# A change to a kernel

A Trainium2 kernel in Tile. Each change is traced through the code before it is run; then its result is given, and at the end why.

## The inputs

From the reference program:

~~~python
D_MODEL = 1024
BATCH = 1
SEQ = 256
DEPTH = 2
GRID_W = 64
D_MIX = D_MODEL
GROUP_W = D_MIX // 4
HEAD_DIM = 64
CONV_A_WIDTH = 31
GQA_HEADS = GROUP_W // HEAD_DIM
GQA_KV_HEADS = 2
CHUNK = 128
SGU_GROUPS = GROUP_W // HEAD_DIM
SGU_GROUP_DIM = GROUP_W // SGU_GROUPS
MLA_HEADS = GROUP_W // HEAD_DIM
MLA_Q_LORA = 3 * D_MODEL // 16
MLA_KV_LORA = D_MODEL // 8
MLA_NOPE = 64
MLA_ROPE = 32
MLA_V = GROUP_W // MLA_HEADS
Q_BLOCK = 128
ROPE_THETA = 10000.0
D_FF = 2816
FFN_CONV_WIDTH = 3
DEEPNORM_ALPHA = (2 * DEPTH) ** 0.25
DEEPNORM_BETA = (8 * DEPTH) ** -0.25
LN_EPS = 1e-5
RMS_EPS = 1e-6
SPLIT_SIZES = (2 * GROUP_W,
               GQA_HEADS * HEAD_DIM,
               GQA_KV_HEADS * HEAD_DIM,
               GQA_KV_HEADS * HEAD_DIM,
               2 * GROUP_W,
               MLA_Q_LORA,
               MLA_KV_LORA,
               MLA_ROPE)
D_IN_PROJ = sum(SPLIT_SIZES)
FFN_RESIDUAL = 0.5
SSD_HEADS = 16
SSD_HEAD_DIM = 64
SSD_GROUPS = 2
BLOCK = 128
def setup_inputs(seed=0):
    out = dict(first_inputs(seed))
    for name, value in second_inputs(seed + 1).items():
        if name != "x":
            out[name + "_2"] = value
    return out
def setup_inputs(seed=0):
    import zlib
    import numpy as np
    out = dict(_drawn_inputs(seed))
    spreads = {}
    factors = {'conv_a_b': 6.826,
     'ln_a_g': 8.0,
     'ln_a_b': 8.0,
     'qk_norm_q': 8.0,
     'qk_norm_k': 8.0,
     'sgu_ln_g': 8.0,
     'sgu_ln_b': 8.0,
     'sgu_b': 8.0,
     'mla_q_norm': 8.0,
     'mla_kv_norm': 8.0,
     'ffn_conv_b': 5.047,
     'mem_norm_2': 7.318,
     'mem_knorm_2': 8.0,
     'ssd_conv_b_2': 3.876,
     'attn_bqkv_2': 4.558,
     'attn_qnorm_2': 7.924,
     'attn_knorm_2': 8.0,
     'attn_sinks_2': 117.503,
     'attn_bo_2': 4.145,
     'xattn_norm_2': 8.0,
     'xattn_qnorm_2': 8.0}
    for name, (base, spread) in spreads.items():
        noise = np.random.default_rng([zlib.crc32(name.encode()), seed]).standard_normal(out[name].shape)
        drawn = base * np.exp(spread * noise) if base else spread * noise
        out[name] = __import__('jax').numpy.asarray(drawn.astype(out[name].dtype))
    for name, factor in factors.items():
        out[name] = (out[name] * factor).astype(out[name].dtype)
    return out
~~~

## The kernel

This version passes the check below. Parts that the changes do not touch are left out, as marked.

~~~python
import math
from contextlib import ExitStack
import numpy as np
import concourse.bass as bass
import concourse.tile as tile
from concourse import mybir
F32 = mybir.dt.float32
F32R = mybir.dt.float32r
AF = mybir.ActivationFunctionType
ALU = mybir.AluOpType
AX = mybir.AxisListType
PSUM = bass.MemoryType.PSUM
P = 128
T = 256
D = 1024
DFF = 2816
NBLK = DFF // P
ALPHA = 4 ** 0.25
LN_EPS = 1e-5
# ... lines 20 to 26 stand in the diff
SWA = "q2 q0 q3 q4 a0 q1 a2 a1 q5 a3 a4 o0 a6 a7 a5 o2 o3 o4 o5 o7 o6 o1"
XA = "q2 Q2 q0 Q0 t2 q1 Q1 t0 q3 s2 t1 Q3 s0 T2 s1 b2 t3 T0 c2 s3 b0 T1 o4 b1 c0 T3 o6 b3 c1 o0 c3 o1 o2 o3 o5 o7"
LATE_RMS, LATE_LN, LATE_BOTH = (10600, 10600), (12400, 0), (18500, 1)
HIGH = 48
XOFF = (48, 48, 0, 48, 0, 0, 48, 48, 0, 0, 48, 48, 0)
WIN_A, WIN_D, WIN_Q, WIN_SV, WIN_U = 0, 4096, 6912, 11008, 13056
BR1 = dict(g6=(0, 384), gcq=(384, 576), gckv=(576, 704), svg=(704, 960), svb=(960, 1216))
BR1_N = 1216
BR_SSD = dict(dtb=(0, 16), alog=(16, 32), dsk=(32, 48))
BR_SWA = dict(gq=(0, 64), gk=(64, 128), sink=(128, 144))
CK = dict(ident=(0, 128), triu=(128, 256), neg=(256, 384), cb=(384, 512), sb=(512, 640),
          cd=(640, 704), sd=(704, 768), corr=(768, 832))
# ... lines 39 to 47 left out
class Kern:
    def __init__(self, tc, ctx, a, out):
# ... lines 50 to 54 left out
        self.wraw = sb("wraw", 3)
        self.whi = sb("whi", 4)
        self.wlo = sb("wlo", 4)
        self.wk = sb("wk", 2)
        self.ps = ctx.enter_context(tc.tile_pool(name="ps", bufs=2, space=PSUM))
# ... lines 60 to 63 left out
        for t in range(2):
            x = self.cp.tile([P, D], F32, name=f"x{t}")
            nc.sync.dma_start(out=x, in_=a["x"][t * P:(t + 1) * P, :])
            self.x.append(x)
# ... lines 68 to 76 left out
    def c(self, n, lo=0, hi=None):
        s, e = CK[n]
        return self.ck[:, s + lo:(e if hi is None else s + hi)]
    def p1(self, n, i):
        s, e = PP[n]
        return self.pp[:, s + i:s + i + 1]
    def bank(self, tag, shape, bufs=None):
        return self.ps.tile(shape, F32, name=tag, tag=tag, bufs=bufs or {"acc": 4, "up": 2, "tr": 2}[tag])
    def load(self, src, n, cut=CUT):
        nc = self.nc
        k = src.shape[0]
        r = self.wraw.tile([P, 2048], F32, name="wr", tag="wr")[:k, :n]
        nc.sync.dma_start(out=r, in_=src)
        h = self.whi.tile([P, 2048 + 64], F32R, name="wh", tag="wh")[:k, HIGH:HIGH + n]
        l = self.wlo.tile([P, 2048], F32R, name="wl", tag="wl")[:k, :n]
        for c in range(0, n, cut):
            s = slice(c, min(n, c + cut))
# ... lines 94 to 96 left out
    def shifted(self, pool, k, name, bufs=1, by=HIGH):
# ... lines 98 to 105 left out
    def defer(self, key, cols, fn):
        if cols:
            self.pending.append([key, cols, fn])
        else:
            fn()
    def settle(self, key):
        for p in [p for p in self.pending if p[0] == key]:
            self.pending.remove(p)
            with self.tc.issue_after(self.last):
                p[2]()
    def passed(self, cols):
# ... lines 117 to 119 left out
        for p in due:
            self.pending.remove(p)
            with self.tc.issue_after(self.last):
                self.fence = p[2](), 30
    def product(self, *args, **kw):
        if self.fence is None:
            m = self.nc.tensor.matmul(*args, **kw)
        else:
            ins, n = self.fence
            self.fence = (ins, n - 1) if n > 1 else None
            with self.tc.issue_after(ins):
                m = self.nc.tensor.matmul(*args, **kw)
        self.last = m.ins
        return m
    def mm3(self, out, sh, sl, mh, ml, first, last):
# ... lines 135 to 137 left out
        mm(out, sl, mh, start=False, stop=last)
        self.passed(3 * math.prod(mh.shape[1:]))
    def mmb(self, out, t, wp, c0, c1, part=range(8)):
        self.settle(("x", t))
        xh, xl = self.xT
        s = slice(t * P, (t + 1) * P)
# ... lines 144 to 164 left out
    def rstd(self, ss, n, scale, eps):
# ... lines 166 to 168 left out
        nc.vector.tensor_scalar(out=v, in0=ss, scalar1=scale, scalar2=eps, op0=ALU.mult, op1=ALU.add)
        nc.gpsimd.tensor_tensor(out=r, in0=v, in1=self.mh[:, 0:1].to_broadcast([P, n]), op=ALU.pow)
        return r
    def gain(self, src, pool=None):
        g = (pool or self.wk).tile([P, D], F32, name="gb", tag="gb", bufs=2)
        self.nc.sync.dma_start(out=g, in_=src.to_broadcast([P, D]))
# ... lines 175 to 191 left out
    def transposes(self, src, n, dst_h, dst_l, w=P, rows=P):
        pt = self.bank("tr", [P, 4, P])
        for k in range(n):
            last = self.nc.tensor.transpose(pt[:w, k, :], src[:, k * w:(k + 1) * w], self.ident)
        self.split(pt[:w, :n, :], dst_h, dst_l)
        return last.ins
    def to_xT(self, src, n, t):
        s = slice(t * P, (t + 1) * P)
        return self.transposes(src, 4, self.xT[0][:, n * 4:n * 4 + 4, s], self.xT[1][:, n * 4:n * 4 + 4, s])
    def norm_ln(self, t, g, b, xT=True, late=(0, 0)):
        nc, x = self.nc, self.x[t]
        m, r = self.ln_stats(x, D)
        for n in range(2):
            s = slice(n * 512, (n + 1) * 512)
            nc.vector.scalar_tensor_tensor(out=x[:, s], in0=x[:, s], scalar=m, in1=g[:, s], op0=ALU.subtract, op1=ALU.mult)
            nc.vector.scalar_tensor_tensor(out=x[:, s], in0=x[:, s], scalar=r, in1=b[:, s], op0=ALU.mult, op1=ALU.add)
            if xT:
                self.defer(("x", t), late[t], lambda n=n, s=s: self.to_xT(x[:, s], n, t))
    def norm_rms(self, t, g, src=None, late=LATE_RMS):
# ... lines 211 to 216 left out
        r = self.rstd(ss[:, 2:3], 1, 1.0 / D, RMS_EPS)
        for n in range(2):
            s = slice(n * 512, (n + 1) * 512)
            xn = self.wk.tile([P, 512], F32, name="xn", tag="xn", bufs=2)
            nc.vector.scalar_tensor_tensor(out=xn, in0=x[:, s], scalar=r[:, 0:1], in1=g[:, s], op0=ALU.mult, op1=ALU.mult)
            self.defer(("x", t), late[t], lambda n=n, xn=xn: self.to_xT(xn, n, t))
    def projector(self, wsrc, nk):
        acc = [[self.bank("acc", [P, 512]) for n in range(2)] for t in range(2)]
        w, cnt = {}, [0, 0]
        def piece(j, oh, ol, kb, tiles=(0, 1)):
# ... lines 227 to 229 left out
            for t in tiles:
                s = slice(t * P, (t + 1) * P)
                first, last = cnt[t] == 0, cnt[t] == nk - 1
                cnt[t] += 1
                for n in range(2):
                    c = slice(n * 512, (n + 1) * 512)
                    for k in range(2):
                        self.mm3(acc[t][n], oh[:, kb + k, s], ol[:, kb + k, s], wh[:, k, c], wl[:, k, c],
                                 first and k == 0, last and k == 1)
        return piece, acc
    def project(self, oh, ol, wsrc, order, early, fin):
        piece, acc = self.projector(wsrc, len(order))
        for j in order[:early]:
            piece(j, oh, ol, 2 * j)
        for t in range(2):
            for j in order[early:]:
                piece(j, oh, ol, 2 * j, (t,))
            fin(t, acc[t])
    def residual(self, t, acc, mode):
        nc = self.nc
        for n in range(2):
            x = self.x[t][:, n * 512:(n + 1) * 512]
            if mode == "alpha":
                nc.vector.scalar_tensor_tensor(out=x, in0=x, scalar=ALPHA, in1=acc[n], op0=ALU.mult, op1=ALU.add)
            elif mode == "half":
                nc.vector.scalar_tensor_tensor(out=x, in0=acc[n], scalar=0.5, in1=x, op0=ALU.mult, op1=ALU.add)
            else:
                nc.vector.tensor_tensor(out=x, in0=acc[n], in1=x, op=ALU.add)
    def finisher(self, mode, post, last=False):
        def fin(t, acc):
            self.residual(t, acc, mode)
            if t == 0 and not last:
# ... lines 262 to 264 left out
    def ffn(self, wi, wo, conv, fin, nj=11, tail=3, nf=2, between=None):
        nc, tc = self.nc, self.tc
        with tc.tile_pool(name="ffn", bufs=2) as fp:
            G = {}
# ... lines 269 to 275 left out
            def evac(b, pu):
                j, bb = b // 2, b % 2
                if bb == 0:
                    G[j] = (self.shifted(fp, 2, "gh", tail),
                            fp.tile([P, 2, T], F32R, name="gl", tag="gl", bufs=tail))
                if conv is None:
                    gate, upv = pu[:, 0], pu[:, 1]
                else:
                    y = fp.tile([P, 2, T], F32, name="y", tag="y", bufs=2)
                    for h in range(2):
                        ch = conv * 44 + h * 22 + b
                        w = lambda i: self.p1("fcw", ch * 3 + i)
                        nc.scalar.activation(out=y[:, h], in_=pu[:, h], func=AF.Identity, scale=w(1), bias=self.p1("fcb", ch))
                        nc.vector.scalar_tensor_tensor(out=y[:, h, 1:], in0=pu[:, h, :T - 1], scalar=w(0), in1=y[:, h, 1:], op0=ALU.mult, op1=ALU.add)
                        nc.vector.scalar_tensor_tensor(out=y[:, h, :T - 1], in0=pu[:, h, 1:], scalar=w(2), in1=y[:, h, :T - 1], op0=ALU.mult, op1=ALU.add)
                    gate, upv = y[:, 0], y[:, 1]
                sg = fp.tile([P, T], F32, name="sg", tag="sg", bufs=2)
                nc.scalar.activation(out=sg, in_=gate, func=AF.Silu)
                g = fp.tile([P, T], F32, name="g", tag="g", bufs=2)
                nc.vector.tensor_tensor(out=g, in0=sg, in1=upv, op=ALU.mult)
                self.split(g, G[j][0][:, bb], G[j][1][:, bb])
            def first():
                ws = [self.loadk(wi[:, b * 2048:(b + 1) * 2048], 8, 256) for b in range(nf)]
                us = {}
                pus = [self.bank("acc", [P, 2, T]) for b in range(nf)]
                for t in range(2):
                    for b in range(nf):
                        pt = self.bank("up", [P, 512])
# ... lines 304 to 316 left out
            def up(b):
                w = self.loadk(wi[:, b * 2048:(b + 1) * 2048], 8, 256, 1024 if b > 5 else CUT)
                pu = [self.bank(tag, [P, 2, T]) for tag in ("up", "tr")]
# ... lines 320 to 323 left out
            acc = [[self.bank("acc", [P, 512]) for n in range(2)] for t in range(2)]
# ... lines 325 to 327 left out
            def down(j, t):
                gh, gl = G[j]
                wh, wl = WD[j]
                s = slice(t * P, (t + 1) * P)
                for n in range(2):
                    c = slice(n * 512, (n + 1) * 512)
                    for k in range(2):
                        self.mm3(acc[t][n], gh[:, k, s], gl[:, k, s], wh[:, k, c], wl[:, k, c], j == 0 and k == 0, j == nj - 1 and k == 1)
            for j in range(1, nj):
                for b in (2 * j, 2 * j + 1):
                    if b >= nf:
                        up(b)
# ... lines 340 to 345 left out
            for t in range(2):
                for j in range(nj - tail, nj):
                    down(j, t)
                fin(t, acc[t])
    def softmax(self, sp, sc, nh, w, scale, ri):
        nc = self.nc
        st = sp.tile([P, 4, 2], F32, name="sm", tag="sm", bufs=4)
        nc.vector.reduce_max(out=st[:, 0, :nh], in_=sc[:, :nh, :w], axis=AX.X)
        nc.vector.tensor_scalar(out=st[:, 1, :nh], in0=st[:, 0, :nh], scalar1=-scale, scalar2=None, op0=ALU.mult)
        pr = sp.tile([P, 2, T], F32, name="pr", tag="w2", bufs=6)
        for h in range(nh):
            nc.scalar.activation(out=pr[:, h, :w], in_=sc[:, h, :w], func=AF.Exp, scale=scale, bias=st[:, 1, h:h + 1], accum_out=st[:, 2, h:h + 1])
        nc.vector.reciprocal(out=ri, in_=st[:, 2, :nh])
        return pr
    def rope(self, sp, src, nh, q, C, S, out):
# ... lines 361 to 368 left out
        t5 = bc(S).rearrange("p n (a b q) -> p n a b q", a=2, b=2)
# ... lines 370 to 372 left out
    def mixer1(self, l, fin):
# ... lines 374 to 376 left out
        with tc.tile_pool(name="mx", bufs=1) as sp:
# ... lines 378 to 380 left out
            sgw = sp.tile([P, 4, P], F32, name="sgw", tag="sgw")
            nc.scalar.dma_start(out=sgw, in_=a["sgu_w"][l])
            sgb = sp.tile([P, 2, P], F32, name="sgb", tag="sgb")
            for h in range(2):
                nc.scalar.dma_start(out=sgb[h * 64:(h + 1) * 64], in_=a["sgu_b"][l, h:h + 1].to_broadcast([64, 2, P]))
            oh = self.shifted(sp, 8, "oh")
            ol = sp.tile([P, 8, T], F32R, name="ol", tag="ol")
            aT = sp.tile([P, 2, T + 30], F32, name="aT", tag="aT")
# ... lines 389 to 400 stand in the diff
                nc.scalar.copy(aT[:, :, 15 + t * P:15 + (t + 1) * P], pt[:, :2, :])
            ca = sp.tile([P, 2, T], F32, name="ca", tag="w2", bufs=6)
            taps = [(b, k) for k in range(31) for b in range(2)]
            def conv(n):
                for b, k in taps[:n]:
                    w = self.p1("caw", (l * 2 + b) * 31 + k)
                    if k == 0:
                        nc.vector.tensor_scalar(out=ca[:, b], in0=aT[:, b, 0:T], scalar1=w, scalar2=self.p1("cab", l * 2 + b), op0=ALU.mult, op1=ALU.add)
                    else:
                        nc.vector.scalar_tensor_tensor(out=ca[:, b], in0=aT[:, b, k:k + T], scalar=w, in1=ca[:, b], op0=ALU.mult, op1=ALU.add)
# ... lines 411 to 417 stand in the diff
                    for b in range(2):
                        tr(pt[:, b, :], ca[:, b, ts_], self.ident)
                    pv = pt[:, :2, :].rearrange("p a b -> p (a b)")
# ... lines 421 to 426 stand in the diff
                    for b in range(2):
                        nc.scalar.activation(out=oa[:, b, ts_], in_=pt2[:, b, :], func=AF.Silu, scale=self.p1("lag", l * 2 + b), bias=self.p1("lab", l * 2 + b))
                    self.split(oa[:, :, ts_], oh[:, 0:2, ts_], ol[:, 0:2, ts_])
            qTd = sp.tile([96, 4, T], F32, name="qTd", tag="qTd")
            kTd = sp.tile([96, 4, T], F32, name="kTd", tag="kTd")
            vd = [sp.tile([P, 4, 64], F32, name=f"vd{t}", tag=f"vd{t}") for t in range(2)]
            wl = {}
            def latent(t):
                if t == 0:
                    wl["D"] = [self.loadk(win[:, WIN_D + i * 1408:WIN_D + (i + 1) * 1408], 4, 352) for i in range(2)]
                pd = self.bank("acc", [P, 512])
                self.mmb(pd[:, :352], t, wl["D"], 0, 352)
                self.settle(("x", 1))
                ss = sp.tile([P, 2], F32, name="ssd", tag="ssd", bufs=2)
                jk = sp.tile([P, 384], F32, name="jk1", tag="w15", bufs=6)
                nc.scalar.activation(out=jk[:, :192], in_=pd[:, :192], func=AF.Square, scale=192 ** -0.5, accum_out=ss[:, 0:1])
                nc.scalar.activation(out=jk[:, 192:320], in_=pd[:, 192:320], func=AF.Square, scale=128 ** -0.5, accum_out=ss[:, 1:2])
                r = self.rstd(ss, 2, 1.0, RMS_EPS)
                cn = sp.tile([P, 320], F32, name="cn", tag="w15", bufs=6)
                nc.vector.scalar_tensor_tensor(out=cn[:, :192], in0=pd[:, :192], scalar=r[:, 0:1], in1=bro("gcq"), op0=ALU.mult, op1=ALU.mult)
                nc.vector.scalar_tensor_tensor(out=cn[:, 192:], in0=pd[:, 192:320], scalar=r[:, 1:2], in1=bro("gckv"), op0=ALU.mult, op1=ALU.mult)
# ... lines 448 to 465 stand in the diff
                self.mm3(pk, ch[:, 2, :], cl[:, 2, :], *wl["ukv"], True, True)
                qf = sp.tile([P, 4, 96], F32, name="qf", tag="w15", bufs=6)
                kf = sp.tile([P, 4, 96], F32, name="kf", tag="w15", bufs=6)
                q3 = pq[:, :384].rearrange("p (n w) -> p n w", n=4)
                k3 = pk.rearrange("p (n w) -> p n w", n=4)
                nc.scalar.copy(qf[:, :, :64], q3[:, :, :64])
                self.rope(sp, q3[:, :, 64:], 4, 8, cd, sd, qf[:, :, 64:])
# ... lines 473 to 478 stand in the diff
                        tr(pt[:96, h, :], f[:, h, :], self.ident)
                    nc.scalar.copy(dst[:, :, t * P:(t + 1) * P], pt[:96])
            qkT = sp.tile([P, 3, T], F32, name="qkT", tag="qkT")
            vb = [sp.tile([P, P], F32, name=f"vb{t}", tag=f"vb{t}") for t in range(2)]
            def grouped(t):
                if t == 0:
                    wl["Q"] = [self.loadk(win[:, WIN_Q + i * 2048:WIN_Q + (i + 1) * 2048], 4, 512) for i in range(2)]
                pq = self.bank("acc", [P, 512])
                self.mmb(pq, t, wl["Q"], 0, 512)
                jk = sp.tile([P, 384], F32, name="jk1", tag="w15", bufs=6)
                nc.scalar.activation(out=jk, in_=pq[:, :384], func=AF.Square)
                ss = sp.tile([P, 6], F32, name="ssq", tag="ssq", bufs=2)
                nc.vector.reduce_sum(out=ss, in_=jk.rearrange("p (n w) -> p n w", n=6), axis=AX.X)
                r = self.rstd(ss, 6, 1.0 / 64, RMS_EPS)
                xn = sp.tile([P, 6, 64], F32, name="xq", tag="w15", bufs=6)
                nc.vector.tensor_tensor(out=xn, in0=pq[:, :384].rearrange("p (n w) -> p n w", n=6), in1=bro("g6").rearrange("p (n w) -> p n w", n=6), op=ALU.mult)
                nc.scalar.copy(vb[t], pq[:, 384:])
# ... lines 496 to 535 stand in the diff
                    wl["S"] = self.loadk(win[:, WIN_SV:WIN_SV + 2048], 8, 256)
                pv = self.bank("acc", [P, 512])
                self.mmb(pv[:, :256], t, [wl["S"]], 0, 256)
                sv = sp.tile([P, 256], F32, name=f"sv{t}", tag="w1", bufs=6)
                nc.scalar.activation(out=sv, in_=pv[:, :256], func=AF.Gelu_apprx_tanh)
                m, r = self.ln_stats(sv, 256)
                nc.vector.scalar_tensor_tensor(out=sv, in0=sv, scalar=m, in1=bro("svg"), op0=ALU.subtract, op1=ALU.mult)
                nc.vector.scalar_tensor_tensor(out=sv, in0=sv, scalar=r, in1=bro("svb"), op0=ALU.mult, op1=ALU.add)
                svn[t] = sv
            uT = sp.tile([P, 2, T], F32, name="uT", tag="w2", bufs=6)
            def gated_u():
                wU = self.loadk(win[:, WIN_U:WIN_U + 2048], 8, 256)
                pu = self.bank("up", [P, 2, T])
                for b in range(2):
                    self.mma(pu[:, b], [wU], b * P)
                nc.scalar.activation(out=uT, in_=pu, func=AF.Gelu_apprx_tanh)
            def spatial():
                pc = self.bank("up", [P, 2, T])
                oc = sp.tile([P, 2, T], F32, name="oc", tag="w2", bufs=6)
                for t in range(2):
                    ts_ = slice(t * P, (t + 1) * P)
                    for g in range(4):
                        nc.tensor.matmul(pc[(g % 2) * 64:(g % 2) * 64 + 64, g // 2, ts_], svn[t][:, g * 64:(g + 1) * 64], sgw[:, g, :], start=True, stop=True)
# ... lines 559 to 574 stand in the diff
                fin(t, proj[1][t])
    def memory(self):
        nc, tc, a = self.nc, self.tc, self.a
        self.memk = self.dr.tile([P, 8, T], F32, name="memk")
        self.memv = self.dr.tile([P, 2, D], F32, name="memv")
        with tc.tile_pool(name="mem", bufs=1) as sp:
            g = self.gain(a["mem_norm_2"])
            gk = sp.tile([P, T], F32, name="gk")
            nc.sync.dma_start(out=gk, in_=a["mem_knorm_2"].to_broadcast([P, T]))
            self.new_xT()
            for t in range(2):
                m = sp.tile([P, D], F32, name=f"m{t}")
                nc.sync.dma_start(out=m, in_=a["mem"][t * P:(t + 1) * P, :])
                self.norm_rms(t, g, src=m, late=(0, 0))
            for n in range(4):
                w = [self.loadk(a["mem_wkv"][:, n * 4096 + i * 2048:n * 4096 + (i + 1) * 2048], 4, 512) for i in range(2)]
                for t in range(2):
                    pm = self.bank("acc", [P, 512])
                    self.mmb(pm, t, w, 0, 512)
                    v = sp.tile([P, 512], F32, name="mv", tag="mv", bufs=3)
                    if n < 2:
                        ss = sp.tile([P, 2], F32, name="ms", tag="ms", bufs=2)
                        for h in range(2):
                            nc.scalar.activation(out=v[:, h * T:(h + 1) * T], in_=pm[:, h * T:(h + 1) * T], func=AF.Square, scale=1.0 / 16, accum_out=ss[:, h:h + 1])
# ... lines 599 to 604 left out
                        kt = sp.tile([P, 4, P], F32, name="kt", tag="kt", bufs=2)
                        nc.scalar.copy(kt, pt)
                        nc.scalar.dma_start(out=self.memk[:, n * 4:n * 4 + 4, t * P:(t + 1) * P], in_=kt)
# ... lines 608 to 610 left out
    def xattn(self, i_, fin):
        nc, tc, a = self.nc, self.tc, self.a
        with tc.tile_pool(name="xa", bufs=1) as sp:
# ... lines 614 to 617 left out
            oh = self.shifted(sp, 8, "oh")
            ol = sp.tile([P, 8, T], F32R, name="ol")
            wq = a["xattn_wq"][i_]
            w = {}
            def query_a(i):
# ... lines 623 to 625 left out
                held["p", i] = self.bank("acc", [P, 512])
                self.mmb(held["p", i], t, w[n], 0, 512, range(4))
            def query(i):
                t, n = i % 2, i // 2
                pq = held.pop(("p", i))
                self.mmb(pq, t, w[n], 0, 512, range(4, 8))
                ss = sp.tile([P, 2], F32, name="xs", tag="xs", bufs=2)
                qn = sp.tile([P, 512], F32, name="qn", tag="qn", bufs=2)
                for h in range(2):
                    nc.scalar.activation(out=qn[:, h * T:(h + 1) * T], in_=pq[:, h * T:(h + 1) * T], func=AF.Square, scale=1.0 / 16, accum_out=ss[:, h:h + 1])
                r = self.rstd(ss, 2, 1.0, RMS_EPS)
                for h in range(2):
                    nc.vector.scalar_tensor_tensor(out=qn[:, h * T:(h + 1) * T], in0=pq[:, h * T:(h + 1) * T], scalar=r[:, h:h + 1], in1=gq, op0=ALU.mult, op1=ALU.mult)
                held["q", i] = qn
            def query_t(i):
                t, n = i % 2, i // 2
                ts_ = slice(t * P, (t + 1) * P)
                self.transposes(held.pop(("q", i)), 4, qh[:, n * 4:n * 4 + 4, ts_], ql[:, n * 4:n * 4 + 4, ts_])
            kv, held = [], {}
            def scores(i):
                t, n = i % 2, i // 2
                if not kv:
                    kv.append(self.loadk(self.memk.rearrange("p a b -> p (a b)"), 8, T))
                    kv.append(self.loadk(self.memv.rearrange("p a b -> p (a b)"), 2, D))
                mk = kv[0]
                ts_ = slice(t * P, (t + 1) * P)
                sc = self.bank("up", [P, 2, T])
                for h in range(2):
                    for k in range(2):
                        b = n * 4 + h * 2 + k
                        self.mm3(sc[:, h], qh[:, b, ts_], ql[:, b, ts_], mk[0][:, b, :], mk[1][:, b, :], k == 0, k == 1)
                rr = sp.tile([P, 2], F32, name="ri", tag="ri", bufs=4)
                held["s", i] = self.softmax(sp, sc, 2, T, 1.0 / 16, rr), rr
            def weights_t(i):
                pr, rr = held.pop(("s", i))
                ph = sp.tile([P, 4, P], F32R, name="ph", tag="ph", bufs=2)
                pl = sp.tile([P, 4, P], F32R, name="pl", tag="pl", bufs=2)
                self.transposes(pr.rearrange("p a b -> p (a b)"), 4, ph, pl)
                held["w", i] = ph, pl, rr
            def values(i):
                n = i // 2
                mv = kv[1]
                ph, pl, rr = held.pop(("w", i))
                po = self.bank("acc", [P, 2, T])
                for h in range(2):
                    c = slice((2 * n + h) * T, (2 * n + h + 1) * T)
                    for k in range(2):
                        self.mm3(po[:, h], ph[:, h * 2 + k, :], pl[:, h * 2 + k, :], mv[0][:, k, c], mv[1][:, k, c], k == 0, k == 1)
                ot = sp.tile([P, 2, T], F32, name="ot", tag="ot", bufs=2)
                nc.vector.tensor_tensor(out=ot, in0=po, in1=rr.unsqueeze(2).to_broadcast([P, 2, T]), op=ALU.mult)
                held["o", i] = ot
            def values_t(i):
                t, n = i % 2, i // 2
                ts_ = slice(t * P, (t + 1) * P)
                ot = held.pop(("o", i))
                self.transposes(ot.rearrange("p a b -> p (a b)"), 4, oh[:, n * 4:n * 4 + 4, ts_], ol[:, n * 4:n * 4 + 4, ts_])
            proj, cnt = [], [0, 0]
            def out(i):
                if not proj:
                    proj.extend(self.projector(a["xattn_wo"][i_], 4))
                proj[0](i // 2, oh, ol, i // 2 * 2, (i % 2,))
                cnt[i % 2] += 1
                if cnt[i % 2] == 4:
                    fin(i % 2, proj[1][i % 2])
            fn = dict(q=query_a, Q=query, t=query_t, s=scores, T=weights_t, b=values, c=values_t, o=out)
            for step in XA.split():
                fn[step[0]](int(step[1:]))
    def ssd(self, fin):
# ... lines 694 to 699 left out
        with tc.tile_pool(name="sd", bufs=1) as sp:
# ... lines 701 to 717 left out
            def gate_z(i):
# ... lines 719 to 722 left out
                pz = self.bank("acc", [P, 512])
# ... lines 724 to 726 left out
            xd, e, q, s2, dt, adt, nac = f("xd"), f("e"), f("q"), f("s2"), f("dt"), f("adt"), f("nac")
# ... lines 728 to 731 left out
            def steps(_):
                pw = self.bank("up", [P, 2, T])
# ... lines 734 to 748 left out
                V.tensor_tensor(out=s2, in0=e, in1=e, op=ALU.mult)
                V.tensor_scalar(out=q, in0=s2, scalar1=1.0 / 19, scalar2=None, op0=ALU.mult)
                for k in (17, 15, 13, 11, 9, 7, 5, 3):
                    V.scalar_tensor_tensor(out=q, in0=q, scalar=1.0 / k, in1=s2, op0=ALU.add, op1=ALU.mult)
# ... lines 753 to 756 left out
                pa = self.bank("up", [P, 2, P])
# ... lines 758 to 766 left out
            def conv(pu, ch, out):
                y = sp.tile([P, T], F32, name="cy", tag="cy", bufs=2)
                w = lambda k: self.p1("scw", ch * 4 + k)
                nc.scalar.activation(out=y, in_=pu, func=AF.Identity, scale=w(3), bias=self.p1("scb", ch))
# ... lines 771 to 773 left out
            def xbc(i, out):
                w = self.loadk(win[:, XBC + i * 2048:XBC + (i + 1) * 2048], 8, 256)
                pu = self.bank("up", [P, 2, T])
                for b in range(2):
                    self.mma(pu[:, b], [w], b * P)
                for b in range(2):
                    conv(pu[:, b], 2 * i + b, out[:, b])
            CT = sp.tile([P, 2, T], F32, name="CT")
# ... lines 782 to 784 left out
            def bmat(_):
# ... lines 786 to 791 left out
                for g in range(2):
                    for c in range(2):
                        s = slice(c * P, (c + 1) * P)
# ... lines 795 to 797 left out
            def xpart(i):
# ... lines 799 to 806 left out
                s = slice((i % 2) * 256, (i % 2 + 1) * 256)
                nc.scalar.copy(xs[i // 2][:, :, s], pt.rearrange("p t b n -> p t (b n)"))
            def decays(g):
                Es = []
                dte = sp.tile([P, 8], F32, name="dte", tag="dte", bufs=2)
                for q4 in range(2):
                    E = k4("E").rearrange("p a (b c) -> p (a b) c", b=2).rearrange("p j (c l) -> p j c l", c=2)
                    for jp in range(2):
# ... lines 815 to 822 left out
                        for jj in range(2):
                            j = g * 8 + q4 * 4 + jp * 2 + jj
                            for c in range(2):
                                nc.scalar.activation(out=E[:, jp * 2 + jj, c, :], in_=pa[:, jj, c, :], func=AF.Exp, bias=nac[:, c, j:j + 1])
                    nc.vector.tensor_copy(dte[:, q4 * 4:q4 * 4 + 4].unsqueeze(2), E[:, :, 0, P - 1:P])
                    for c in range(2):
                        nc.vector.tensor_tensor(out=E[:, :, c, :], in0=E[:, :, c, :], in1=cb[:, g, c, :].unsqueeze(1).to_broadcast([P, 4, P]), op=ALU.mult)
                    Es.append(E)
                dec[g] = Es, dte
            def core(g):
                Es, dte = dec.pop(g)
                gs = slice(g * 512, (g + 1) * 512)
# ... lines 835 to 851 left out
                for t in range(2):
                    py = self.bank("up", [P, 512])
# ... lines 854 to 863 left out
                    s = slice(t * P, (t + 1) * P)
                    self.transposes(y, 4, yh[:, :, s], yl[:, :, s])
                ys[g] = yh, yl
            U = [sp.tile([P, 2, T + 16], F32, name=f"U{i}") for i in range(3)]
            for i in range(3):
                nc.gpsimd.memset(U[i][:, :, 0:16], 0.0)
            def pool(g):
                w = self.loadk(win[:, POOL + g * 2048:POOL + (g + 1) * 2048], 8, 256)
                pu = self.bank("up", [P, 2, T])
                for b in range(2):
                    self.mma(pu[:, b], [w], b * P)
                nc.scalar.copy(U[0][:, :, 16:], pu)
                src = U[0]
                for lv in range(g + 1):
                    d = 1 << lv
                    dst = U[1 + lv % 2]
# ... lines 880 to 885 left out
                nc.vector.scalar_tensor_tensor(out=pm, in0=src[:, :, 16:], scalar=1.0 / (2 << g), in1=U[0][:, :, 16:], op0=ALU.mult, op1=ALU.subtract)
# ... lines 887 to 889 left out
            def pool_out(g):
                mh, ml = pooled.pop(g)
                pw = [v.rearrange("p (k n) -> p k n", k=2) for v in self.load(a["pool_w"][:, g * 512:(g + 1) * 512], 512)]
                po = self.bank("up", [P, 2, T])
                for b in range(2):
                    for k in range(2):
                        c = slice(b * P, (b + 1) * P)
                        self.mm3(po[:, b], pw[0][:, k, c], pw[1][:, k, c], mh[:, k], ml[:, k], k == 0, k == 1)
                ph, pl = r2("ph"), r2("pl")
                for b in range(2):
                    sc = self.p1("psc", 2 * g + b)
                    nc.scalar.activation(out=ph[:, b, :], in_=po[:, b], func=AF.Identity, scale=sc)
                    nc.vector.scalar_tensor_tensor(out=pl[:, b, :], in0=po[:, b], scalar=sc, in1=ph[:, b, :].bitcast(F32), op0=ALU.mult, op1=ALU.subtract)
                yp[g] = ph, pl
            proj = []
            def out(i, tiles=(0, 1)):
                if not proj:
                    proj.extend(self.projector(wout, 8))
                if i < 4:
                    proj[0](i, *ys[i // 2], 2 * (i % 2), tiles)
                else:
                    proj[0](i, *yp[i - 4], 0, tiles)
            dec, ys, yp, pooled = {}, {}, {}, {}
            fn = dict(z=gate_z, t=steps, C=lambda _: xbc(5, CT), B=bmat, x=xpart, e=decays, y=core, p=pool, w=pool_out, o=out)
# ... lines 914 to 920 left out
    def swa(self, fin):
        nc, tc, a = self.nc, self.tc, self.a
        tr = nc.tensor.transpose
        with tc.tile_pool(name="sw", bufs=1) as sp:
# ... lines 925 to 936 left out
            oh = self.shifted(sp, 8, "oh")
            ol = sp.tile([P, 8, T], F32R, name="ol")
            wl = {}
            def qkv(i):
                gi, t = i // 2, i % 2
                c0 = (1024, 0, 512)[gi]
                ts_ = slice(t * P, (t + 1) * P)
                if t == 0:
                    wl[gi] = [self.loadk(a["attn_wqkv"][:, gi * 4096 + k * 2048:gi * 4096 + (k + 1) * 2048], 4, 512) for k in range(2)]
                pq = self.bank("acc", [P, 512])
# ... lines 947 to 952 left out
                x3 = x[:, :nh * 64].rearrange("p (n w) -> p n w", n=nh)
# ... lines 954 to 969 left out
            acc = {}
            def attend(i):
                qt, b, ip = i // 4, i // 2 % 2, i % 2
                qs = slice(qt * P, (qt + 1) * P)
                w = P * (qt + 1)
                if ip == 0:
                    acc[qt, b] = self.bank("up", [P, 8, 64]), sp.tile([P, 4, 8], F32, name="st", tag="st", bufs=2)
                po, st = acc[qt, b]
                scs = [self.bank("acc", [P, 2, T]) for u in range(2)]
                for m in range(2):
                    for u in range(2):
                        k = b * 4 + ip * 2 + m
                        hs = slice(u * 64, (u + 1) * 64)
                        nc.tensor.matmul(scs[u][:, m, :w], qT[hs, k, qs], kT[hs, b, :w], start=True, stop=True)
                for u in range(2):
                    S = sp.tile([P, 2, T], F32, name="S", tag="S", bufs=3)
                    sl = [(ip * 2 + m) * 2 + u for m in range(2)]
                    for m in range(2):
                        h = heads[b * 8 + sl[m]]
                        nc.vector.tensor_tensor_reduce(out=S[:, m, :w], in0=scs[u][:, m, :w], in1=ali[:, h, T - w:], scale=1.0, scalar=sink[:, h:h + 1], op0=ALU.add, op1=ALU.max, accum_out=st[:, 0, sl[m]:sl[m] + 1])
                    for m in range(2):
                        k = sl[m]
                        h = heads[b * 8 + k]
                        nc.vector.tensor_scalar(out=st[:, 1, k:k + 1], in0=st[:, 0, k:k + 1], scalar1=-1.0, scalar2=None, op0=ALU.mult)
                        nc.scalar.activation(out=S[:, m, :w], in_=S[:, m, :w], func=AF.Exp, bias=st[:, 1, k:k + 1], accum_out=st[:, 2, k:k + 1])
                        nc.scalar.activation(out=st[:, 3, k:k + 1], in_=sink[:, h:h + 1], func=AF.Exp, bias=st[:, 1, k:k + 1])
                    pt = self.bank("tr", [P, 2, 2, P])
                    for m in range(2):
                        for kt in range(qt + 1):
                            tr(pt[:, m, kt, :], S[:, m, kt * P:(kt + 1) * P], self.ident)
                    pT = sp.tile([P, 2, 2, P], F32, name="pT", tag="pT", bufs=2)
                    nc.scalar.copy(pT[:, :, :qt + 1, :], pt[:, :, :qt + 1, :])
                    kv = 2 * b + u
                    for m in range(2):
                        for kt in range(qt + 1):
                            nc.tensor.matmul(po[:, sl[m], :], pT[:, m, kt, :], v[kt][:, kv * 64:(kv + 1) * 64], start=kt == 0, stop=kt == qt)
                if ip == 1:
                    last[0] = nc.vector.tensor_tensor(out=st[:, 2], in0=st[:, 2], in1=st[:, 3], op=ALU.add)
                    nc.vector.reciprocal(out=st[:, 2], in_=st[:, 2])
                    ot = sp.tile([P, 8, 64], F32, name="ot", tag="ot", bufs=2)
                    nc.vector.tensor_tensor(out=ot, in0=po, in1=st[:, 2].unsqueeze(2).to_broadcast([P, 8, 64]), op=ALU.mult)
                    self.transposes(ot.rearrange("p n w -> p (n w)"), 4, oh[:, b * 4:b * 4 + 4, qs], ol[:, b * 4:b * 4 + 4, qs])
            proj = []
            def out(i):
                if not proj:
                    proj.extend(self.projector(a["attn_wo"], 4))
                    with tc.issue_after(last[0].ins):
                        for t in range(2):
                            nc.vector.tensor_tensor(out=self.x[t], in0=self.x[t], in1=bo, op=ALU.add)
                proj[0](i // 2, oh, ol, i // 2 * 2, (i % 2,))
                cnt[i % 2] += 1
                if cnt[i % 2] == 4:
                    fin(i % 2, proj[1][i % 2])
            cnt, last = [0, 0], [None]
            fn = dict(q=qkv, a=attend, o=out)
# ... lines 1025 to 1178 left out
~~~

## The check

Each version is built for the chip and then run in the instruction-level simulator with its race detector on. The run must end, and the outputs must be finite and agree with the reference within bounds. A version can fail by a data race, a semaphore race, a deadlock, NaN or inf, wrong values, a read of memory that it has not written, or a refusal by the build. The simulator fills memory that was never written with NaN and refuses most reads of bytes that still belong to an earlier tile. Tile gives a tile its slot at its first write; tiles of one tag take their slots in the order in which the code first writes them, while other ready work may be reordered; a deadlock over slots is found when the kernel is built. The race detector takes semaphore waits and drains, with what follows from them, as order. Queue order serves between TensorE's matmuls and transposes, except in the row-tile case below; on another engine it does not order a compute instruction's write after an earlier compute instruction's read, whatever the distance. It also counts as data races, when nothing orders them, two engines on one PSUM bank and 32-partition quadrant, reads included; two matmuls from different row tiles of one tiling mode into one bank and quadrant; and two Pool instructions in which different Q7 cores both read or both write the same 16 partitions, the cores being counted from each operand's start partition. A wait on an engine's compute instruction covers its earlier compute instructions. Most reads of SBUF or PSUM bytes last written under another tensor's name are refused, padding included.

## Change 1, to the kernel above

~~~diff
--- before.py
+++ after.py
@@ -20,7 +20,8 @@
 RMS_EPS = 1e-6
 BIG = float(2.0 ** 100)
 CUT = 512
-MIX1 = "D0 A0 D1 A1 Q0 v16 Q1 U d1 S0 v18 b1 S1 d0 c b0 o3 a v28 o2"
+MIX1 = ("D0 A0 E0 D1 H0 A1 F0 E1 H1 F1 G0 Q0 v8 G1 Q1 v8 R0 s0 U v8 p0 R1 w0 s1 S0 v8 S1 p1 x0 w1 s2 x1 c "
+        "v8 o30 p2 o31 w2 v12 s3 o20 x2 p3 w3 a x3 o21 n")
 MIX1_OUT = (1, 0)
 SSD = "z0 t z1 C p0 z2 x0 B x2 x1 p1 e0 x3 w0 w1 y0 z3 o4 o5 e1 p2 p3 o0 o1 w3 y1 w2 o7"
 SSD_OUT = (6, 2, 3)
@@ -389,12 +390,16 @@
             nc.gpsimd.memset(aT[:, :, 0:15], 0.0)
             nc.gpsimd.memset(aT[:, :, T + 15:], 0.0)
             wA = [self.loadk(win[:, WIN_A + i * 2048:WIN_A + (i + 1) * 2048], 4, 512) for i in range(2)]
+            held, proj = {}, []
             def gated(t):
                 pa = self.bank("acc", [P, 512])
                 self.mmb(pa, t, wA, 0, 512)
                 sg = sp.tile([P, 256], F32, name="sig", tag="w1", bufs=6)
                 nc.scalar.activation(out=sg, in_=pa[:, 256:], func=AF.Sigmoid)
                 nc.vector.tensor_tensor(out=sg, in0=pa[:, :256], in1=sg, op=ALU.mult)
+                held["A", t] = sg
+            def gated_t(t):
+                sg = held.pop(("A", t))
                 pt = self.bank("tr", [P, 4, P])
                 for b in range(2):
                     tr(pt[:, b, :], sg[:, b * P:(b + 1) * P], self.ident)
@@ -411,7 +416,6 @@
                 del taps[:n]
             def conv_norm():
                 conv(len(taps))
-                oa = sp.tile([P, 2, T], F32, name="oa", tag="w2", bufs=6)
                 for t in range(2):
                     ts_ = slice(t * P, (t + 1) * P)
                     pt = self.bank("tr", [P, 4, P])
@@ -421,6 +425,12 @@
                     m, r = self.ln_stats(pv, 256)
                     xa = sp.tile([P, 256], F32, name="xa", tag="w1", bufs=6)
                     nc.vector.tensor_scalar(out=xa, in0=pv, scalar1=m, scalar2=r, op0=ALU.subtract, op1=ALU.mult)
+                    held["xa", t] = xa
+            def conv_out():
+                oa = sp.tile([P, 2, T], F32, name="oa", tag="w2", bufs=6)
+                for t in range(2):
+                    ts_ = slice(t * P, (t + 1) * P)
+                    xa = held.pop(("xa", t))
                     pt2 = self.bank("tr", [P, 4, P])
                     for b in range(2):
                         tr(pt2[:, b, :], xa[:, b * P:(b + 1) * P], self.ident)
@@ -448,18 +458,25 @@
                 cd, sd = self.c("cd", t * 32, t * 32 + 32), self.c("sd", t * 32, t * 32 + 32)
                 kr = sp.tile([P, 1, 32], F32, name="kr", tag="kr", bufs=2)
                 self.rope(sp, pd[:, 320:352].unsqueeze(1), 1, 8, cd, sd, kr)
+                held["D", t] = cn, kr
+            def latent_t(t):
+                cn, kr = held.pop(("D", t))
                 pt = self.bank("tr", [P, 4, P])
                 for k in range(2):
                     tr(pt[:96, k, :], cn[:, k * 96:(k + 1) * 96], self.ident)
                 tr(pt[:, 2, :], cn[:, 192:], self.ident)
                 ch = sp.tile([P, 3, P], F32R, name="ch", tag="ch", bufs=1)
                 cl = sp.tile([P, 3, P], F32R, name="cl", tag="cl", bufs=1)
+                held["E", t] = ch, cl, kr
                 self.split(pt[:96, 0:2, :], ch[:96, 0:2, :], cl[:96, 0:2, :])
                 self.split(pt[:, 2, :], ch[:, 2, :], cl[:, 2, :])
+            def latent_up(t):
+                ch, cl, kr = held.pop(("E", t))
+                cd, sd = self.c("cd", t * 32, t * 32 + 32), self.c("sd", t * 32, t * 32 + 32)
                 if t == 0:
                     wl["uq"] = self.loadk(a["w_uq"][l], 2, 384)
                     wl["ukv"] = self.load(a["w_ukv"][l], 512)
-                pq = self.bank("up", [P, 512])
+                pq = self.bank("acc", [P, 512])
                 for k in range(2):
                     self.mm3(pq[:, :384], ch[:96, k, :], cl[:96, k, :], wl["uq"][0][:, k, :], wl["uq"][1][:, k, :], k == 0, k == 1)
                 pk = self.bank("up", [P, 512])
@@ -473,6 +490,9 @@
                 nc.scalar.copy(kf[:, :, :64], k3[:, :, :64])
                 nc.gpsimd.tensor_copy(kf[:, :, 64:], kr.to_broadcast([P, 4, 32]))
                 nc.scalar.copy(vd[t], k3[:, :, 64:])
+                held["F", t] = qf, kf
+            def latent_out(t):
+                qf, kf = held.pop(("F", t))
                 for f, dst in ((qf, qTd), (kf, kTd)):
                     pt = self.bank("tr", [P, 4, P])
                     for h in range(4):
@@ -496,40 +516,53 @@
                 nc.vector.tensor_tensor(out=xn, in0=xn, in1=r.unsqueeze(2).to_broadcast([P, 6, 64]), op=ALU.mult)
                 qk = sp.tile([P, 6, 64], F32, name="qk", tag="w15", bufs=6)
                 self.rope(sp, xn, 6, 16, self.c("cb", t * 64, t * 64 + 64), self.c("sb", t * 64, t * 64 + 64), qk)
+                held["Q", t] = qk
+            def grouped_t(t):
+                qk = held.pop(("Q", t))
                 pt = self.bank("tr", [P, 4, P])
                 q2 = qk.rearrange("p n w -> p (n w)")
                 for k in range(3):
                     tr(pt[:, k, :], q2[:, k * P:(k + 1) * P], self.ident)
                 nc.scalar.copy(qkT[:, :, t * P:(t + 1) * P], pt[:, :3, :])
-            def attend(scores, vget, scale, kb, qt):
-                qs = slice(qt * P, (qt + 1) * P)
-                po = self.bank("up", [P, 512])
+            def operands(i, u, m, qs):
+                if i < 2:
+                    return qTd[:, 2 * u + m, qs], kTd[:, 2 * u + m, :]
+                return qkT[u * 64:(u + 1) * 64, m, qs], qkT[u * 64:(u + 1) * 64, 2, :]
+            def scores(i):
+                qs = slice(i % 2 * P, (i % 2 + 1) * P)
                 ri = sp.tile([P, 4], F32, name="ri", tag="ri", bufs=2)
-                scs = [self.bank("acc", [P, 2, T]) for u in range(2)]
+                scs = [self.bank("up" if proj else "acc", [P, 2, T]) for u in range(2)]
                 for m in range(2):
                     for u in range(2):
-                        lh, rh = scores(u, m, qs)
-                        nc.tensor.matmul(scs[u][:, m, :], lh, rh, start=True, stop=True)
-                for u in range(2):
-                    pr = self.softmax(sp, scs[u], 2, T, scale, ri[:, 2 * u:2 * u + 2])
+                        nc.tensor.matmul(scs[u][:, m, :], *operands(i, u, m, qs), start=True, stop=True)
+                held["s", i] = [self.softmax(sp, scs[u], 2, T, (96 if i < 2 else 64) ** -0.5, ri[:, 2 * u:2 * u + 2]) for u in range(2)], ri
+            def weights_t(i):
+                prs, ri = held.pop(("s", i))
+                pTs = []
+                for pr in prs:
                     pt = self.bank("tr", [P, 4, P])
                     for m in range(2):
                         for kt in range(2):
                             tr(pt[:, m * 2 + kt, :], pr[:, m, kt * P:(kt + 1) * P], self.ident)
                     pT = sp.tile([P, 4, P], F32, name="pT", tag="w2", bufs=6)
                     nc.scalar.copy(pT, pt)
+                    pTs.append(pT)
+                held["p", i] = pTs, ri
+            def values(i):
+                pTs, ri = held.pop(("p", i))
+                po = self.bank("up", [P, 512])
+                for u in range(2):
                     for m in range(2):
                         for kt in range(2):
-                            nc.tensor.matmul(po[:, (2 * u + m) * 64:(2 * u + m + 1) * 64], pT[:, m * 2 + kt, :], vget(u, m, kt), start=kt == 0, stop=kt == 1)
+                            v = vd[kt][:, 2 * u + m, :] if i < 2 else vb[kt][:, u * 64:(u + 1) * 64]
+                            nc.tensor.matmul(po[:, (2 * u + m) * 64:(2 * u + m + 1) * 64], pTs[u][:, m * 2 + kt, :], v, start=kt == 0, stop=kt == 1)
                 ot = sp.tile([P, 4, 64], F32, name="ot", tag="w1", bufs=6)
                 nc.vector.tensor_tensor(out=ot, in0=po[:, :256].rearrange("p (n w) -> p n w", n=4), in1=ri.unsqueeze(2).to_broadcast([P, 4, 64]), op=ALU.mult)
-                self.transposes(ot.rearrange("p n w -> p (n w)"), 2, oh[:, kb:kb + 2, qs], ol[:, kb:kb + 2, qs])
-            def att_d(qt):
-                attend(lambda u, m, qs: (qTd[:, 2 * u + m, qs], kTd[:, 2 * u + m, :]),
-                       lambda u, m, kt: vd[kt][:, 2 * u + m, :], 96 ** -0.5, 6, qt)
-            def att_b(qt):
-                attend(lambda u, m, qs: (qkT[u * 64:(u + 1) * 64, m, qs], qkT[u * 64:(u + 1) * 64, 2, :]),
-                       lambda u, m, kt: vb[kt][:, u * 64:(u + 1) * 64], 64 ** -0.5, 2, qt)
+                held["w", i] = ot
+            def values_t(i):
+                qs = slice(i % 2 * P, (i % 2 + 1) * P)
+                kb = 6 if i < 2 else 2
+                self.transposes(held.pop(("w", i)).rearrange("p n w -> p (n w)"), 2, oh[:, kb:kb + 2, qs], ol[:, kb:kb + 2, qs])
             svn = {}
             def gate(t):
                 if t == 0:
@@ -559,16 +592,21 @@
                     nc.vector.tensor_tensor(out=oc[:, :, ts_], in0=pc[:, :, ts_], in1=sgb, op=ALU.add)
                 nc.vector.tensor_tensor(out=oc, in0=oc, in1=uT, op=ALU.mult)
                 self.split(oc, oh[:, 4:6, :], ol[:, 4:6, :])
-            fn = dict(A=gated, v=conv, a=lambda _: conv_norm(), D=latent, Q=grouped, d=att_d, b=att_b, S=gate,
-                      U=lambda _: gated_u(), c=lambda _: spatial())
-            proj = []
             def out(j, tiles=(0, 1)):
                 if not proj:
                     proj.extend(self.projector(wout, 4))
                 proj[0](j, oh, ol, 2 * j, tiles)
-            fn["o"] = out
+            fn = dict(A=gated, v=conv, D=latent, F=latent_up, Q=grouped, s=scores, w=values, S=gate,
+                      U=lambda _: gated_u(), c=lambda _: spatial(), o=lambda i: out(i // 10, (i % 10,)))
+            late = dict(H=gated_t, a=lambda _: conv_norm(), n=lambda _: conv_out(), E=latent_t, G=latent_out, R=grouped_t,
+                        p=weights_t, x=values_t)
             for step in MIX1.split():
-                fn[step[0]](int(step[1:] or 0))
+                k, i = step[0], int(step[1:] or 0)
+                if k in fn:
+                    fn[k](i)
+                else:
+                    with tc.issue_after(self.last):
+                        late[k](i)
             for t in range(2):
                 for j in MIX1_OUT:
                     out(j, (t,))
~~~

### Trace

1. Hunks in diff order.
   - `MIX1` becomes a longer step list, with `o30`-style codes.
   - `gated` is cut at `sg` (tag w1), and `gated_t` does its transposes (bank tag tr, then `aT`).
   - `conv_norm` loses `oa` and hands `xa` (w1) to `conv_out`, which writes `oa` (w2) and `oh[:, 0:2]`.
   - `latent` is cut into D, `latent_t` (E: `ch`/`cl`, one slot each), `latent_up` (F: `pq` moves from up to acc) and `latent_out` (G: `qTd`, `kTd`).
   - `grouped` is cut at `qk` (w15), and `grouped_t` writes `qkT`.
   - `attend` becomes `scores`, `weights_t`, `values`, `values_t`. `scs` comes from up once `proj` is non-empty.
   - The dispatcher wraps the transposing steps in `tc.issue_after(self.last)`, and `out` goes per tile.

2. Step string. The two literals join with a space, since the first ends in `"c "`. The order is D0 A0 E0 D1 H0 A1 F0 E1 H1 F1 G0 Q0 v8 G1 Q1 v8 R0 s0 U v8 p0 R1 w0 s1 S0 v8 S1 p1 x0 w1 s2 x1 c v8 o30 p2 o31 w2 v12 s3 o20 x2 p3 w3 a x3 o21 n. Every letter is in `fn` or `late`. `o30` gives `out(3, (0,))` and `o21` gives `out(2, (1,))`. Each `held` key is stored before it is popped: A by H, D by E, E by F, F by G, Q by R, s by p, p by w, w by x, xa by n.

3. Is everything written before its read? `aT` needs H0 and H1, and the first `v8` comes after both. Taps: 5 × 8 + 12 = 52 of 62, and `conv(len(taps))` in `a` runs the last 10. The first two taps initialise both halves of `ca`. s0 and s1 read all of `kTd`, and G0 and G1 precede them. s2 reads `qkT` after R0 and R1. `values` reads `vd` (F0, F1) or `vb` (Q0, Q1). `c` reads `svn` from S0 and S1 and `uT` from U. All are earlier in the string.

4. Projection. Piece j=3 reads `oh[:, 6:8]`: o30 needs x0 and o31 needs x1, and both are earlier. Piece 2 reads `oh[:, 4:6]` from `c`, before o20. The tail runs j=1 (x2, x3) and then j=0 (`n`) for each tile. Each tile receives 3, 2, 1, 0, so `cnt[t]` runs 0..3 and `last` falls on 3 = nk-1. The weight caching in `piece` is left out, but `xattn` already calls it one tile at a time.

5. Values. For i<2 the operands are `qTd[:, 2 * u + m, qs]`, scale 96^-0.5 and kb=6; otherwise they are `qkT`, 64^-0.5 and kb=2. These equal the removed lambdas. `i % 2` is the query tile. `cd` and `sd` are redefined in `latent_up`. Numbers are unchanged.

6. Can acc (4 banks) block? The sequence is pd0, pa0, pd1, pa1, pq of F0, pq of F1, Q0, Q1, s0 (2), s1 (2), S0, S1, s2 (2), then the four projection banks. Each earlier tile is drained by elementwise work belonging to its own step. After o30 and o31 the four are held to `fin`. Does anything ask for acc then? s3 is the only scores step left, and `"up" if proj else "acc"` sends it to up; p, w, x, a and n use tr and up. This closes.

7. up (2 banks): pk of F0, pk of F1, U, w0, w1, c, w2, s3 (2), w3. Before s3, the only reader of w2's `po` is `ot`, which is in w2 itself. s3's two banks are emptied by its own softmax before w3 needs one. tr (2 banks): every tile is emptied by a copy, split, normalise or activation in the same step; none is held across steps.

8. Tag w2 (6 slots). `ca` stays from the first v8 to `a`. Then pr of s0 (2), `uT`, pT of p0 (2): full at 6. pr of s1 takes the slots p0 frees; pT of p1 takes those w0 frees; pr of s2 those p1 frees. `oc` in `c` needs one with `ca`, `uT` and s2's two pr live, and w1 has let p1's two go. pT of p2 fits, s3 follows w2, and `oa` comes after `ca` is gone. Would a strict ring make the seventh tile wait on `ca`? Slots come from a free pool, so the long-lived `ca` is passed over.

9. Tag w1 (6): sig0 and sig1 end at H. Then ot0, sv0, sv1, ot1 are at most four live; later ot2, ot3, xa0, xa1. Tag `ri` (2): w0 precedes s1, w1 precedes s2, w2 precedes s3. `kr` (2): one per tile, dropped at F. `ch` and `cl` have one slot, and F0 (reader) stands before E1 (next writer).

10. Tag w15 (6): cn0 ends at E0 and cn1 at E1. At F1, qf0, kf0, qf1, kf1 are four live. At Q0, qf1 and kf1 remain beside jk, xn and qk0. The tags of `rope`'s temporaries are left out. If they shared w15, a writer could wait for G0 or G1, but those need only qf/kf, a tr bank and the last product, never the waiting temporary. No cycle.

11. Can `issue_after` close a cycle? It adds edges from late transposes to an earlier product. G0 waits for F1's matmul, which needs an acc and an up bank, `ch`, `cl` and weights, none released by G0. p0 waits for U's matmul, which needs one up bank. p1 waits for S1's, whose acc slots come from s0's softmax, which needs pr slots that are free without p1. p2 waits for o30's, which needs nothing from p2. n waits for o21's, which needs nothing from n. `self.last` is set by D0's products before E0, the first late step, assuming the unseen `mm` in `mm3` is `product`.

12. Weight slots (wh and wl, 4 each): wA 2 + D 2 fill all four. `uq` and `ukv` first appear in F0, after A1 and D1, the last readers of wA and D. Q's two are last used in Q1; U and S follow. Pieces 3, 2, 1, 0 take at most four together. This closes.

13. Row tiles. In s2 and s3, `u` selects partitions 0-63 or 64-127 as contraction rows, so the two are different row tiles. The Trainium skill's PSUM page says such tiles must not share a bank. `scs[0]` and `scs[1]` are separate live tiles in both acc and up, hence separate banks. The earlier user of each bank is released through an elementwise read that is waited on.

14. Engines. `latent_up` reads `pq` from acc where it read up before: still PSUM, read by ScalarE and `rope`. Any GpSimd touch would be barred, but the bank tag does not change the memory. No new Pool instruction or dtype appears, no tag grows, and SBUF use is unchanged.

15. Weighing. No fault was found. The riskiest new access is s3's scores while the projection holds all four acc banks, closed by `"up" if proj else "acc"`. Next is w2 with `ca` held long, closed by the count in step 8. The forecast is that the version runs and agrees with the reference; the remaining doubt lies in `rope`'s and `piece`'s unseen lines.

Verdict before the run: it passes the check (chance of passing: 88 in 100).

### Result

The version passed the check. It also gave the right result on a Trainium2 chip.

## Why change 1 passed

A near version deadlocked:

~~~text
DeadlockException: Deadlock detected!
Tile gb_1721 (needed by I-1722, InstDMACopy from kernel.py::175) is waiting for a slot of tag 'gb' (without tag= or offset=, a tile's tag is its name) of pool 'wk' (bufs=2); all of that tag's slots are held by gb_595, gb_597.
Tile acc_1447 (needed by I-1449, InstMatmult from kernel.py::537) is waiting for a slot of tag 'acc' (without tag= or offset=, a tile's tag is its name) of pool 'ps' (bufs=4); all of that tag's slots are held by acc_1369, acc_1370, acc_1371, acc_1372.
[cut]
~~~

From that version to this one:

~~~diff
--- before.py
+++ after.py
@@ -391,5 +391,5 @@
             nc.gpsimd.memset(aT[:, :, T + 15:], 0.0)
             wA = [self.loadk(win[:, WIN_A + i * 2048:WIN_A + (i + 1) * 2048], 4, 512) for i in range(2)]
-            held = {}
+            held, proj = {}, []
             def gated(t):
                 pa = self.bank("acc", [P, 512])
@@ -532,5 +532,5 @@
                 qs = slice(i % 2 * P, (i % 2 + 1) * P)
                 ri = sp.tile([P, 4], F32, name="ri", tag="ri", bufs=2)
-                scs = [self.bank("acc", [P, 2, T]) for u in range(2)]
+                scs = [self.bank("up" if proj else "acc", [P, 2, T]) for u in range(2)]
                 for m in range(2):
                     for u in range(2):
@@ -593,5 +593,4 @@
                 nc.vector.tensor_tensor(out=oc, in0=oc, in1=uT, op=ALU.mult)
                 self.split(oc, oh[:, 4:6, :], ol[:, 4:6, :])
-            proj = []
             def out(j, tiles=(0, 1)):
                 if not proj:
~~~

The easiest place to break was s3. `o30` runs `proj.extend(self.projector(wout, 4))`, whose `acc` list makes four tiles of tag acc, all that `"acc": 4` allows; o30 and o31 first write them, both before s3. Tile 1's pair is free only after its `fin`, which needs piece j=1 on the second token half of `oh[:, 2:4]`, from x3, hence from w3, p3 and s3. Tile 0's pair also needs piece j=0, which reads what `n` writes; n's tr tiles are first written after p3's, and p3 needs s3. If s3 itself asks for acc, the ring closes.

Here `"up" if proj else "acc"` sends s3 to up. The two up tiles before it are c's `pc` and w2's `po`, and each is emptied by elementwise work in its own step. `scores` reads the list that `out` fills; moving `proj` beside `held` does not affect that, since no step is called before either place.

The near version had `self.bank("acc", [P, 2, T])` for every scores step. Its message fits: acc_1447, needed by matmult I-1449, waits while acc_1369 to acc_1372, four consecutive tiles, hold the tag. Line 537 of that version is the matmul in `scores`, as the hunk that starts at line 532 shows. In `mixer1` only the projector makes four acc tiles in a row, and s3 is the only scores step after it, so the holders are the projection's and acc_1447 is s3's first `scs`. The wait for gb_1721 likely follows from the same ring, since the later norm's gain cannot load until earlier readers finish.

The rule, all slots held by tiles whose release depends on the waiter, comes from the message and the code. The near version gave no program for a chip.

The trace in hindsight. The forecast was right, and step 6 decided it: it asked who wants acc after o30 and found s3 alone, sent to up. Its order and step 7's up order agree with the string. Recounted: 5 × 8 + 12 = 52 of 62 taps, w2 full at 6, five w15 tiles at Q0 without `rope`'s temporaries.

Step 13 overstates: "such tiles must not share a bank". The PSUM page forbids different row tiles only to access one bank at the same time. Separate tiles satisfy either form.

Steps 4, 10, 11 and 12 rest partly on left-out lines: the caching in `piece`, the temporaries of `rope`, `mm` in `mm3`. The pass settles that none of these deadlocks this version; it does not show what the lines say.

To carry over. When steps are interleaved so that an accumulator claims every slot of a PSUM tag before all its inputs exist, list each later step that feeds it and check that none takes a tile of that tag.
